# A change to a kernel

A Trainium2 kernel in Tile. Each change is traced through the code before it is run; then its result is given, and at the end why.

## The inputs

From the reference program:

~~~python
D_MODEL = 1024
BATCH = 1
SEQ = 1024
DEPTH = 1
N_MIXERS = 2
N_ATTN_LAYERS = (DEPTH + N_MIXERS - 1) // N_MIXERS
N_FOURIER_LAYERS = DEPTH // N_MIXERS
N_DIFF_HEADS = 8
DIFF_HEAD_DIM = D_MODEL // N_DIFF_HEADS // 2
DIFF_V_DIM = 2 * DIFF_HEAD_DIM
Q_BLOCK = 128
N_FOURIER_GROUPS = 4
FOURIER_GROUP_DIM = D_MODEL // N_FOURIER_GROUPS
N_EXPERT_GROUPS = 4
EXPERTS_PER_GROUP = 4
N_EXPERTS = N_EXPERT_GROUPS * EXPERTS_PER_GROUP
EXPERT_TOP_K = 2
D_EXPERT = D_MODEL // 2
N_ADA = 6
ADA_INIT_SCALE = 0.5
EPS = 1e-6
kernel_name = "hybrid_diffattn_fnet_hmoe_adaln"
_drawn_inputs = setup_inputs
def setup_inputs(seed: int = 0) -> dict:
    key = jax.random.key(seed)
    ks = jax.random.split(key, 24)
    D = D_MODEL
    def nrm(k, shape, scale):
        return jax.random.normal(k, shape, jnp.float32) * scale
    return {
        "x": nrm(ks[0], (BATCH, SEQ, D), 1.0),
        "c": nrm(ks[1], (BATCH, D), 1.0),
        "ada_w": nrm(ks[2], (DEPTH, D, N_ADA * D), ADA_INIT_SCALE * D ** -0.5),
        "ada_b": nrm(ks[3], (DEPTH, N_ADA * D), 0.02),
        "norm_mix": 1.0 + nrm(ks[4], (DEPTH, D), 0.02),
        "norm_ffn": 1.0 + nrm(ks[5], (DEPTH, D), 0.02),
        "attn_w_in": nrm(ks[6], (N_ATTN_LAYERS, D, 3 * D), D ** -0.5),
        "attn_lam_q1": nrm(ks[7], (N_ATTN_LAYERS, DIFF_HEAD_DIM), 0.1),
        "attn_lam_k1": nrm(ks[8], (N_ATTN_LAYERS, DIFF_HEAD_DIM), 0.1),
        "attn_lam_q2": nrm(ks[9], (N_ATTN_LAYERS, DIFF_HEAD_DIM), 0.1),
        "attn_lam_k2": nrm(ks[10], (N_ATTN_LAYERS, DIFF_HEAD_DIM), 0.1),
        "attn_subln": 1.0 + nrm(ks[11], (N_ATTN_LAYERS, DIFF_V_DIM), 0.02),
        "attn_w_out": nrm(ks[12], (N_ATTN_LAYERS, N_DIFF_HEADS * DIFF_V_DIM, D), (N_DIFF_HEADS * DIFF_V_DIM) ** -0.5),
        "fourier_w_in": nrm(ks[13], (N_FOURIER_LAYERS, D, D), D ** -0.5),
        "fourier_w_out": nrm(ks[14], (N_FOURIER_LAYERS, D, D), D ** -0.5),
        "router_group_w": nrm(ks[15], (DEPTH, D, N_EXPERT_GROUPS), D ** -0.5),
        "router_group_b": nrm(ks[16], (DEPTH, N_EXPERT_GROUPS), 0.01),
        "router_expert_w": nrm(ks[17], (DEPTH, D, N_EXPERT_GROUPS, EXPERTS_PER_GROUP), D ** -0.5),
        "router_expert_b": nrm(ks[18], (DEPTH, N_EXPERT_GROUPS, EXPERTS_PER_GROUP), 0.01),
        "expert_w_gate": nrm(ks[19], (DEPTH, N_EXPERTS, D, D_EXPERT), D ** -0.5),
        "expert_w_up": nrm(ks[20], (DEPTH, N_EXPERTS, D, D_EXPERT), D ** -0.5),
        "expert_w_down": nrm(ks[21], (DEPTH, N_EXPERTS, D_EXPERT, D), D_EXPERT ** -0.5),
        "norm_final": 1.0 + nrm(ks[22], (D,), 0.02),
    }
def setup_inputs(seed=0):
    import zlib
    import numpy as np
    out = dict(_drawn_inputs(seed))
    spreads = {}
    factors = {'norm_mix': 8.0,
     'norm_ffn': 5.288,
     'attn_lam_q1': 41.56,
     'attn_lam_k1': 60.744,
     'attn_lam_q2': 8.0,
     'attn_lam_k2': 8.0,
     'attn_subln': 7.882,
     'router_group_b': 8.0,
     'router_expert_b': 8.0,
     'norm_final': 8.038}
    for name, (base, spread) in spreads.items():
        noise = np.random.default_rng([zlib.crc32(name.encode()), seed]).standard_normal(out[name].shape)
        drawn = base * np.exp(spread * noise) if base else spread * noise
        out[name] = __import__('jax').numpy.asarray(drawn.astype(out[name].dtype))
    for name, factor in factors.items():
        out[name] = (out[name] * factor).astype(out[name].dtype)
    return out
~~~

## The kernel

This version passes the check below. Parts that the changes do not touch are left out, as marked.

~~~python
import concourse.bass as bass
import concourse.tile as tile
from concourse import mybir
F32 = mybir.dt.float32
F32R = mybir.dt.float32r
BF = mybir.dt.bfloat16
F16 = mybir.dt.float16
I32 = mybir.dt.int32
AF = mybir.ActivationFunctionType
OP = mybir.AluOpType
AX = mybir.AxisListType
PSUM = bass.MemoryType.PSUM
DRAM = bass.MemoryType.DRAM
P = 128
S = 1024
D = 1024
KT = D // P
TB = S // P
H = 8
DH = 64
G = 4
E = 4
NE = G * E
F = 512
EPS = 1e-6
LAM_INIT = 0.2
PAD_ROWS = P
def f(ap):
    return ap.bitcast(F32)
def build(tc, x, c, ada_w, ada_b, norm_mix, norm_ffn, w_in, lq1, lk1, lq2, lk2, subln, w_out,
# ... lines 31 to 37 left out
    def bcast(row):
        return row.to_broadcast([P, row.shape[-1]])
    const = tc.alloc_tile_pool(name="const", bufs=1)
    dram = tc.alloc_tile_pool(name="dram", bufs=1, space=DRAM)
    od = dram.tile([H, P, S], F32, name="od")
    h2d = dram.tile([S + PAD_ROWS, D], F32, name="h2d")
    accd = dram.tile([S + PAD_ROWS, D], F32, name="accd")
    modd = dram.tile([4, D], F32, name="modd")
# ... lines 46 to 48 left out
    ident = const.tile([P, P], F32, name="ident")
    epst = const.tile([P, 1], F32, name="epst")
    scol = const.tile([P, KT], F32, name="scol")
    shcol = const.tile([P, KT], F32, name="shcol")
    gcol = const.tile([P, 1], F32, name="gcol")
    nlam = const.tile([P, 1], F32, name="nlam")
    L = const.tile([P, TB, 20], F32, name="L")
    hpool = tc.alloc_tile_pool(name="hT", bufs=1)
    hH = hpool.tile([P, KT, S], F32R, name="hH", tag="hH")
    hL = hpool.tile([P, KT, S], F32R, name="hL", tag="hL")
    wpool = tc.alloc_tile_pool(name="w", bufs=2)
    WB = 2
    negd_pool = tc.alloc_tile_pool(name="negd", bufs=1)
    negd = negd_pool.tile([P, 1920], F16, name="negd")
    ones = negd_pool.tile([P, P], F32, name="ones")
    onesm = negd_pool.tile([P, P], F32, name="onesm")
    cols = negd_pool.tile([P, 40], F32, name="cols")
    ps = tc.alloc_tile_pool(name="ps", bufs=1, space=PSUM)
    st = tc.alloc_tile_pool(name="start", bufs=1)
    def ps_s():
        return ps.tile([P, S], F32, name="S", bufs=2)
    def ps_mm():
        return ps.tile([P, 512], F32, name="mm", bufs=2)
    def ps_tp():
        return ps.tile([P, 4, P], F32, name="tp")
    def ps_av():
        return ps.tile([P, 512], F32, name="av")
    LD = 16
    def ld_tile():
        return st.tile([P, D], F32, name="ld", bufs=LD)
    crow = st.tile([8, P], F32, name="crow")
    nc.sync.dma_start(crow, c.rearrange("b (k p) -> (b k) p", p=P))
    xb = []
    for t in range(TB):
        xt = ld_tile()
        nc.sync.dma_start(xt, x[t * P:(t + 1) * P])
        xb.append(xt)
    rows = st.tile([32, P], F32, name="rows")
    nc.scalar.dma_start(rows[0:8], norm_mix.rearrange("b (k p) -> (b k) p", p=P))
    nc.scalar.dma_start(rows[8:24], ada_b[:, 0:2 * D].rearrange("b (k p) -> (b k) p", p=P))
    nc.scalar.dma_start(rows[24:25], subln)
    NQ = 4
    QC = D // NQ
    KQ = KT // NQ
    adv = ada_w[:, 0:2 * D].rearrange("(k p) (j n) -> p k j n", p=P, j=2)
    aw = {}
    def load_aw(qt):
        for kh in range(0, KT, 2):
            a = ld_tile().rearrange("p (k j n) -> p k j n", k=2, j=2)
            for j in range(2):
                nc.sync.dma_start(a[:, :, j], adv[:, kh:kh + 2, j, qt * QC:(qt + 1) * QC])
            for i in range(2):
                aw[qt, kh + i] = a[:, i]
    Q, K, V = {}, {}, {}
    WS = {}
    def load_raw_w(h, m, raw=None):
        if raw is None:
            raw = wpool.tile([P, KT, P], F32, name="wraw", bufs=2)
        n0 = m * D + h * P
        nc.sync.dma_start(raw, w_in[:, :, n0:n0 + P])
        return raw
    def split_w(h, m, raw, pool=None, eng=nc.gpsimd):
        nb = 1 if pool else 2
        wh = (pool or wpool).tile([P, KT, P], F32R, name="wh", bufs=nb)
        wl = (pool or wpool).tile([P, KT, P], F32R, name="wl", bufs=nb)
        nc.scalar.copy(wh, raw)
        eng.tensor_tensor(wl, raw, f(wh), op=OP.subtract)
        WS[h, m] = (wh, wl)
    def load_split(h, m):
        split_w(h, m, load_raw_w(h, m))
# ... lines 119 to 121 left out
    idn = st.tile([P, P], F32, name="idn")
# ... lines 123 to 128 left out
    condc = const.tile([P, KT], F32, name="condc")
    cond = st.tile([P, KT], F32, name="cond")
# ... lines 131 to 134 left out
    xT = st.tile([P, KT, S], F32, name="xT")
    ss = st.tile([P, TB], F32, name="ss")
    rst = st.tile([P, TB], F32, name="rst")
    def square(t):
        nc.scalar.activation(ps_s(), xb[t], AF.Square, accum_out=ss[:, t:t + 1])
    def macc_step(qt, k):
        a = aw[qt, k]
        if k == 0:
            MA[qt] = st.tile([P, 2, QC], F32, name="macc", bufs=1)
            nc.vector.tensor_scalar(MA[qt], a, condc[:, 0:1], None, op0=OP.mult)
        else:
            nc.vector.scalar_tensor_tensor(MA[qt], a, condc[:, k:k + 1], MA[qt], op0=OP.mult, op1=OP.add)
    MA = {}
# ... lines 148 to 157 left out
    for t in range(TB):
# ... lines 159 to 164 left out
        for kk in range(2):
# ... lines 166 to 173 left out
            if t >= 6 and kk == 1:
                late.append((dst, pt))
            else:
                nc.vector.tensor_copy(dst, pt)
        if t == 3:
            pc = ps_av()
            nc.tensor.transpose(pc[:, 0:25], rows[0:25], ident[0:25, 0:25])
            nc.vector.tensor_copy(cols[:, 8:33], pc[:, 0:25])
    while late:
        nc.scalar.copy(*late.pop())
    for m in (1, 0):
# ... lines 185 to 188 left out
    def mod_quarter(qt):
# ... lines 190 to 207 left out
        for k in ks:
            eng = nc.gpsimd if k < 2 * KQ + 1 else nc.vector
            eng.tensor_tensor(hL[:, k], x2[k], f(hH[:, k]), op=OP.subtract)
    def chain_mm(pq, h, m, ch, k):
        wh, wl = WS[h, m]
        n = slice(ch * 512, (ch + 1) * 512)
        for i, (w, t) in enumerate(((wh, hH), (wh, hL), (wl, hH))):
            nc.tensor.matmul(pq, w[:, k], t[:, k, n], start=(k == 0 and i == 0), stop=(k == KT - 1 and i == 2))
            yield
    def quarter_chains(qt, ms, at=None):
        for k in range(qt * KQ, (qt + 1) * KQ):
            if at and k == qt * KQ + 1:
                at()
            for i in range(3):
                for m, ch in ms:
                    wh, wl = WS[0, m]
                    w, t = ((wh, hH), (wl, hH), (wh, hL))[i]
                    nc.tensor.matmul(chains[m, ch], w[:, k], t[:, k, ch * 512:(ch + 1) * 512],
                                     start=(k == 0 and i == 0), stop=(k == KT - 1 and i == 2))
# ... lines 227 to 233 left out
    for qt in range(NQ):
        if qt + 1 < NQ:
            quarter_chains(qt, order, lambda: mod_quarter(qt + 1))
        else:
            quarter_chains(qt, order[:3])
            quarter_chains(qt, order[3:])
    nc.vector.tensor_scalar(gcol, cols[:, 32:33], 1.0 - LAM_INIT, None, op0=OP.mult)
    lamv = st.tile([P, 4, DH], F32, name="lamv")
    for i, a in enumerate((lq1, lk1, lq2, lk2)):
        nc.sync.dma_start(lamv[:, i], bcast(a))
    lsum = st.tile([P, 2], F32, name="lsum")
    for i in range(2):
        lj = st.tile([P, DH], F32, name="lj")
# ... lines 247 to 251 left out
    zr = st.tile([P, 256], F32, name="zr")
# ... lines 253 to 257 left out
    at = tc.alloc_tile_pool(name="attn", bufs=1, reuse_waits="tile")
    at2 = tc.alloc_tile_pool(name="attn2", bufs=1, side="right", reuse_waits="tile")
    def evac_q(h, ch, pq):
        sc = DH ** -0.5 * 2.0 ** (h + 1)
        a = at.tile([P, 2, 512], F32R, name="Q", bufs=3)
        nc.scalar.activation(a[0:64, 0], pq[0:64], AF.Copy, scale=sc)
        nc.scalar.activation(a[64:128, 1], pq[64:128], AF.Copy, scale=sc)
        nc.vector.scalar_tensor_tensor(a[64:128, 0], pq[0:64], sc, f(a[0:64, 0]), op0=OP.mult, op1=OP.subtract)
        nc.vector.scalar_tensor_tensor(a[0:64, 1], pq[64:128], sc, f(a[64:128, 1]), op0=OP.mult, op1=OP.subtract)
        Q[h, ch] = a
    def evac_k(h, ch, pk):
        if ch == 0:
            K[h, 0] = at.tile([P, 3, S], F32R, name="K", bufs=2)
# ... lines 271 to 281 left out
    def evac_v(h, ch, pv):
        vt = at.tile([P, 512], F32, name="vt")
        nc.scalar.copy(vt, pv)
        return vt
    def finish_v(h, ch, vt):
        pt = ps_mm()
        for i in range(4):
            nc.tensor.transpose(pt[:, i * P:(i + 1) * P], vt[:, i * P:(i + 1) * P], ident)
            yield
        v = at.tile([P, 2, 512], F32R, name="V", bufs=4)
        nc.scalar.copy(v[:, 0], pt)
        nc.vector.tensor_tensor(v[:, 1], pt, f(v[:, 0]), op=OP.subtract)
        V[h, ch] = v
    def mm_gen(h, m, ch):
        pq = ps_mm()
        for k in range(KT):
            yield from chain_mm(pq, h, m, ch, k)
        return pq
# ... lines 300 to 325 left out
    def fill(n):
        while n > 0 and fill_q and fill_q[0][0] <= now[0]:
            try:
                next(fill_q[0][1])
                n -= 1
            except StopIteration:
                fill_q.pop(0)
    def until(d, key):
        while key not in d:
            fill(1)
    def qk(h, qb):
        ch, qo = divmod(qb, 4)
        until(K, (h, 1))
        until(Q, (h, ch))
# ... lines 340 to 354 left out
        for m in range(2):
            e = at2.tile([P, S], F32, name="E", bufs=4)
            mn = at2.tile([P, 1], F32, name="mn", bufs=4)
# ... lines 358 to 360 left out
            sm = at2.tile([P, 1], F32, name="sm", bufs=4)
            nc.scalar.activation(e, e, AF.Exp, bias=mn, scale=-1.0, accum_out=sm)
            r = at2.tile([P, 1], F32, name="r", bufs=4)
            nc.vector.reciprocal(r, sm)
            es.append(e)
            rs.append(r)
        r2 = at2.tile([P, 1], F32, name="r2", bufs=4)
        nc.scalar.activation(es[0], es[0], AF.Copy, scale=rs[0])
# ... lines 369 to 371 left out
    AT = {}
    def tr(h, qb, a, kk):
        if qb % 2 == 0 and kk == 0:
            AT[h, qb // 2] = (at2.tile([P, KT, 256], F32R, name="aH", bufs=2),
                              at2.tile([P, KT, 256], F32R, name="aL", bufs=2))
# ... lines 377 to 382 left out
        with tc.high_priority(offset=60):
            nc.scalar.copy(th[:, kk * 4:kk * 4 + 4, q], pt)
            nc.vector.tensor_tensor(tl[:, kk * 4:kk * 4 + 4, q], pt, f(th[:, kk * 4:kk * 4 + 4, q]), op=OP.subtract)
    def av(h, qp):
        until(V, (h, 0))
        until(V, (h, 1))
        th, tl = AT[h, qp]
        po = ps_av()
        o = po[:, 0:256]
        for k in range(KT):
            v = V[h, k // 4]
            vk = slice((k % 4) * P, (k % 4) * P + P)
            nc.tensor.matmul(o, v[:, 0, vk], th[:, k], start=(k == 0), stop=False)
            nc.tensor.matmul(o, v[:, 0, vk], tl[:, k], start=False, stop=False)
            nc.tensor.matmul(o, v[:, 1, vk], th[:, k], start=False, stop=(k == KT - 1))
        sq = at2.tile([P, 256], F32, name="sq", bufs=2)
        nc.scalar.activation(sq, o, AF.Square)
        return h, qp, po, sq
    def av_norm(h, qp, po, sq):
        o = po[:, 0:256]
        ms = po[:, 256:512]
        nc.tensor.matmul(ms, onesm, sq, start=True, stop=True)
        nc.scalar.activation(sq, ms, AF.Ln, bias=epst)
        nc.scalar.activation(sq, sq, AF.Exp, scale=-0.5)
        on = at2.tile([P, 256], F32, name="on", bufs=2)
        nc.vector.scalar_tensor_tensor(on, o, gcol, sq, op0=OP.mult, op1=OP.mult)
        nc.sync.dma_start(od[h, :, qp * 256:(qp + 1) * 256], on)
    def mod_gen():
        for j in range(8):
            c0 = 2 * D + j * 512
            acc = at2.tile([P, 512], F32, name="macc2")
            aws = []
            for k in range(KT):
                a = at2.tile([P, 512], F32, name="aw2", bufs=2)
# ... lines 417 to 422 left out
            bb = at2.tile([1, 512], F32, name="bb", tag="aw2", bufs=2)
# ... lines 424 to 428 left out
    A = {}
# ... lines 430 to 446 left out
    def post_consts():
        cst = at.tile([P, 3, D], F32, name="K", bufs=2)
        g1b, sh2b, s2b = (cst[:, i] for i in range(3))
        nfb = at.tile([P, D], F32, name="V", bufs=4)
        nc.sync.dma_start(g1b, bcast(modd[0:1]))
        nc.sync.dma_start(sh2b, bcast(modd[1:2]))
        nc.sync.dma_start(s2b, bcast(modd[2:3]))
        nc.sync.dma_start(nfb, bcast(norm_ffn))
        nc.vector.scalar_tensor_tensor(s2b, s2b, 1.0, nfb, op0=OP.add, op1=OP.mult)
        return g1b, sh2b, s2b
    def router_bias():
        srow = at2.tile([8, P], F32, name="srow", tag="on", bufs=2)
# ... lines 459 to 461 left out
        shc = at2.tile([P, KT], F32, name="shc", tag="sq", bufs=2)
        nc.vector.tensor_copy(shc, pt[:, 0:8])
        sw = at2.tile([P, KT, 20], F32, name="sw", tag="on", bufs=2)
# ... lines 465 to 469 left out
    WO = []
    def load_wo(h):
        if not WO:
            WO.append(hpool.tile([P, H, D], F32R, name="woH", tag="hH"))
            WO.append(hpool.tile([P, H, D], F32R, name="woL", tag="hL"))
        wr = wpool.tile([P, D], F32, name="wraw", bufs=2)
        nc.sync.dma_start(wr, w_out[:, h])
        nc.scalar.copy(WO[0][:, h], wr)
        nc.gpsimd.tensor_tensor(WO[1][:, h], wr, f(WO[0][:, h]), op=OP.subtract)
    def post_gen(cst):
        g1b, sh2b, s2b = cst
        st = {}
        def load(t):
            tk = slice(t * P, (t + 1) * P)
            orw = wpool.tile([P, H, P], F32, name="wraw", bufs=2)
            nc.sync.dma_start(orw, od.rearrange("h p t -> p h t")[:, :, tk])
            oH = wpool.tile([P, H, P], F32R, name="wh", bufs=2)
            oL = wpool.tile([P, H, P], F32R, name="wl", bufs=2)
            nc.scalar.copy(oH, orw)
            nc.vector.tensor_tensor(oL, orw, f(oH), op=OP.subtract)
            st[t] = [oH, oL]
        def chunk(t, n):
# ... lines 492 to 494 left out
            for h in range(H):
                for s, (w, wt) in enumerate(((oH, WO[0]), (oH, WO[1]), (oL, WO[0]))):
                    nc.tensor.matmul(py, w[:, h], wt[:, h, ns], start=(h == 0 and s == 0), stop=(h == H - 1 and s == 2))
                    yield
# ... lines 499 to 509 left out
        def trans(t, kk, pt=None):
            a = st[t][2]
            if kk == 0:
                st[t].append(at.tile([P, KT, P], F32, name="Q", bufs=3))
            h2T = st[t][6]
            if pt is None:
                pt = ps_tp() if kk == 0 else ps_av().rearrange("p (a b) -> p a b", b=P)
            for i in range(4):
                k = kk * 4 + i
                nc.tensor.transpose(pt[:, i], a[:, k * P:(k + 1) * P], ident)
                yield
            nc.scalar.copy(h2T[:, kk * 4:kk * 4 + 4], pt)
        def write_h2(t):
            a, rst = st[t][2], st[t][5]
            nc.vector.scalar_tensor_tensor(a, a, rst, sh2b, op0=OP.mult, op1=OP.add)
            nc.sync.dma_start(h2d[t * P:(t + 1) * P], a)
        def router(t, ks, pl):
            h2T = st[t][6]
            for k in ks:
                nc.tensor.matmul(pl, h2T[:, k], wr20[:, k], start=(k == 0), stop=(k == KT - 1))
                yield
            if k == KT - 1:
                nc.vector.scalar_tensor_tensor(L[:, t], pl, st[t][5], br20, op0=OP.mult, op1=OP.add)
        def pl_tp():
            return ps_tp().rearrange("p a b -> p (a b)")[:, 0:20]
        load(0)
        for t in range(TB):
            if t + 1 < TB:
                while now[0] < 7 * 8 + 2 * ((t + 1) // 2) + 4 and now[0] < 64:
                    yield
                load(t + 1)
            tg, nb = ("V", 4) if t % 2 else ("Q", 3)
            xt = at.tile([P, D], F32, name="xt", tag="V", bufs=4)
            nc.sync.dma_start(xt, x[t * P:(t + 1) * P])
            st[t] += [at.tile([P, D], F32, name="hrow", tag=tg, bufs=nb), xt,
                      const.tile([P, 2], F32, name="s2", bufs=2), const.tile([P, 1], F32, name="r2", bufs=2)]
# ... lines 546 to 576 left out
    wr20 = negd_pool.tile([P, KT, 20], F32, name="wr20")
    nc.sync.dma_start(wr20[:, :, 0:4], rgw[0].rearrange("(k p) g -> p k g", p=P))
    nc.sync.dma_start(wr20[:, :, 4:20], rew[0].rearrange("(k p) g e -> p k (g e)", p=P))
    br20 = negd_pool.tile([P, 20], F32, name="br20")
# ... lines 581 to 583 left out
    for h in range(1, H):
        fill_q.append(((h - 1) * 8 + (h > 1), gens.get(h) or qkv_gen(h)))
    mods = mod_gen()
    pend = None
    norm_pend = None
    for i, (h, qb) in enumerate(seq):
        now[0] = i
        if h == H - 1 and qb == 2:
            until(Q, (h, 1))
        if h == H - 1 and qb in (2, 3):
            for j in range(4):
                load_wo((qb - 2) * 4 + j)
            if qb == 3:
                cst = post_consts()
                fill_q.append((7 * 8 + 4, post_gen(cst)))
        if i + 1 < len(seq):
            A[seq[i + 1]] = qk(*seq[i + 1])
        fill(4)
# ... lines 602 to 610 left out
        tr(h, qb, A[h, qb], 1)
        fill(5)
        if i >= 2:
            for _ in range(2 if i % 4 == 0 else 1):
                next(mods, None)
        if qb % 2 == 1:
            pend = (h, qb // 2)
    WP = {}
    NP = 12
    NSLOT = 16
    HP = 100
    NRAW = 8
    NEARLY = 3
    PLO = (2, 3)
    CNT = 62
    XPH = (70, 84)
    SMM = 92
    NARM = 2
    GAT = 198
    M2 = 64
    PRV = (60, 72, 84, 100, 106, 200, 201, 201)
    PRV2 = (90, 96, 102, 200, 200, 201, 201, 201)
    FIN = (-1, 92, 201)
    SPL = (0, 0, 0, 0, 10, 20, 30, 40, 80, 90, 300, 300)
    RAW = {}
    def load_raw(e, i):
        raw = mwr.tile([P, 1024], F32, name="wraw", bufs=NRAW)
        if i < 8:
            src = (wg if i % 2 == 0 else wu)[0, e].rearrange("(k p) n -> p k n", p=P)
            hf, kk = i // 4, (i // 2) % 2
            nc.sync.dma_start(raw.rearrange("p (k n) -> p k n", k=4),
                              src[:, kk * 4:kk * 4 + 4, hf * 256:hf * 256 + 256])
        else:
            nc.sync.dma_start(raw, wd[0, e, (i - 8) * P:(i - 7) * P])
        RAW[e, i] = raw
    nslot = [0]
    def slot_tiles():
        pool, nb = (mwr, NEARLY) if nslot[0] % NSLOT < NEARLY else (mw, NSLOT - NEARLY)
        nslot[0] += 1
        return [pool.tile([P, 1024], F32R, name=n, bufs=nb) for n in ("whi", "wlo")]
    def split_hi(e, i):
        if (e, i) not in WP:
            WP[e, i] = slot_tiles()
        nc.scalar.copy(WP[e, i][0], RAW[e, i])
    def split_lo(e, i, eng=None):
        high, low = WP[e, i]
        eng = eng or (nc.gpsimd if i in ((6, 7) if e == NE - 1 else PLO) else nc.vector)
        eng.tensor_tensor(low, RAW[e, i], f(high), op=OP.subtract)
    def split_piece(e, i):
        split_hi(e, i)
        split_lo(e, i)
    nraw, nsplit = [0], [0]
    def raw_to(n):
        while nraw[0] < min(n, NE * NP):
            load_raw(*divmod(nraw[0], NP))
            nraw[0] += 1
    def split_to(n, done=0):
        while nsplit[0] < min(n, NE * NP):
            if done == 0:
                split_piece(*divmod(nsplit[0], NP))
            nsplit[0] += 1
            raw_to(nsplit[0] + NRAW)
    now[0] = 64
    fill(6)
    norm_pend = av(*pend)
    fill(12)
    av_norm(*norm_pend)
    at2.release()
    mwr = tc.alloc_tile_pool(name="moewr", bufs=1, side="right", reuse_waits="tile")
    raw_to(NRAW)
    for i in range(NEARLY):
        split_hi(0, i)
        split_lo(0, i, nc.gpsimd)
    nsplit[0] = NEARLY
    raw_to(NRAW + NEARLY)
    fill(1 << 30)
    at.release()
    ps.release()
    negd_pool.release()
    wpool.release()
    hpool.release()
    mp = tc.alloc_tile_pool(name="moe", bufs=1, reuse_waits="tile")
    mps = tc.alloc_tile_pool(name="moep", bufs=1, space=PSUM, reuse_waits="tile")
    mw = tc.alloc_tile_pool(name="moew", bufs=1, reuse_waits="tile")
    iop = mp.tile([P, P], F32, name="iop", tag="xa")
    nc.gpsimd.iota(iop, pattern=[[1, P]], base=0, channel_multiplier=-1, allow_small_or_imprecise_dtypes=True)
    scr2 = mp.tile([P, D], F32, name="scr2", tag="xb")
    ut = scr2[:, 256:320].bitcast(BF)
# ... lines 699 to 701 left out
    io1 = mp.tile([P, P + M2], BF, name="io1")
    nc.gpsimd.iota(io1, pattern=[[1, P + M2]], base=1, channel_multiplier=0, allow_small_or_imprecise_dtypes=True)
    pri = mp.tile([P, 4], F32, name="pri")
    nc.gpsimd.iota(pri, pattern=[[-1, 4]], base=4, channel_multiplier=0, allow_small_or_imprecise_dtypes=True)
    pj = mp.tile([P, 1], F32, name="pj")
    nc.gpsimd.iota(pj, pattern=[[0, 1]], base=S, channel_multiplier=1, allow_small_or_imprecise_dtypes=True)
    njn = mp.tile([P, 1], F32, name="njn")
    nc.gpsimd.iota(njn, pattern=[[0, 1]], base=0, channel_multiplier=-1, allow_small_or_imprecise_dtypes=True)
    g2b = mp.tile([P, D], F32, name="g2b")
    nc.scalar.dma_start(g2b, bcast(modd[3:4]))
    mhalf = mp.tile([P, 1], F32, name="mhalf")
    nc.gpsimd.memset(mhalf, -0.5)
    v = nc.vector
    scr = mp.tile([P, D], F32, name="scr", tag="yo")
    used = [0]
    def rtile(n, *shape, dt=F32):
# ... lines 718 to 724 left out
        if dt != F32:
            a = a.bitcast(dt)
        if len(shape) == 1:
            return a
        names = ["d%d" % i for i in range(len(shape))]
        return a.rearrange("p (%s) -> p %s" % (" ".join(names), " ".join(names)),
                           **{k: d for k, d in zip(names[1:], shape[1:])})
    prib = pri[:, None, :].to_broadcast([P, TB, 4])
    def first_max(name, src, mx):
        v.tensor_reduce(mx, src, axis=AX.X, op=OP.max)
        o = rtile(name, TB, 4)
        wm = rtile(name + "w", TB)
        v.tensor_tensor(o, src, mx[:, :, None].to_broadcast([P, TB, 4]), op=OP.is_equal)
        yield o
        v.tensor_tensor(o, o, prib, op=OP.mult)
        v.tensor_reduce(wm, o, axis=AX.X, op=OP.max)
        yield
        v.tensor_tensor(o, o, wm[:, :, None].to_broadcast([P, TB, 4]), op=OP.is_equal)
        yield
    aux = mp.tile([P, TB, NE, 6], BF, name="aux")
    ti = scr2[:, 0:P].rearrange("p (t e) -> p t e", t=TB)
    nc.gpsimd.iota(ti, pattern=[[0, TB], [0, NE]], base=0, channel_multiplier=1,
                   allow_small_or_imprecise_dtypes=True)
    nc.gpsimd.tensor_copy(aux[:, :, :, 0], ti)
    ti2 = scr2[:, P:2 * P].rearrange("p (t e) -> p t e", t=TB)
    nc.gpsimd.iota(ti2, pattern=[[P, TB], [0, NE]], base=-S, channel_multiplier=0,
                   allow_small_or_imprecise_dtypes=True)
    nc.gpsimd.tensor_copy(aux[:, :, :, 1], ti2)
# ... lines 753 to 790 left out
    v.tensor_scalar(w1, d2, 1.0, None, op0=OP.add)
    mkb = rtile("mkb", TB, NE, dt=BF)
    v.tensor_tensor(mkb.rearrange("p t (g e) -> p t g e", g=G), oGb, t4[:, :, None, :].to_broadcast([P, TB, G, E]),
                    op=OP.mult)
    ppos = mps.tile([P, TB, NE], F32, name="idx")
    nc.tensor.matmul(ppos, ut, mkb, start=True, stop=False)
    for t in range(TB - 1):
        nc.tensor.matmul(ppos[:, t + 1:], ob, mkb[:, t:t + 1].to_broadcast([P, TB - 1 - t, NE]),
                         start=False, stop=(t == TB - 2))
    v.reciprocal(w1, w1)
    v.tensor_tensor(w1, w1, gw, op=OP.mult)
    v.tensor_tensor(d2, d2, w1, op=OP.mult)
    pos1 = mp.tile([P, TB, NE], F32, name="pos1")
    v.scalar_tensor_tensor(pos1, ppos, 1.0, mkb, op0=OP.add, op1=OP.mult)
    pcnt = mps.tile([P, NE], F32, name="idx")
    for t in range(TB):
        nc.tensor.matmul(pcnt, ob, mkb[:, t], start=(t == 0), stop=(t == TB - 1))
    cnt = mp.tile([P, NE], I32, name="cnt")
    gates = rtile("gates", TB, G, E)
    gr = gates.rearrange("p t g e -> p t (g e)")
    def gate_parts():
        ew = rtile("ew", TB, E)
        v.tensor_tensor(ew, o1, w1[:, :, None].to_broadcast([P, TB, E]), op=OP.mult)
        v.tensor_tensor(t4, o2, d2[:, :, None].to_broadcast([P, TB, E]), op=OP.mult)
        v.tensor_tensor(ew, ew, t4, op=OP.add)
        v.tensor_tensor(gates, oGb, ew[:, :, None, :].to_broadcast([P, TB, G, E]), op=OP.mult)
        for i in range(3):
            v.tensor_copy(aux[:, :, :, 3 + i], gr)
            if i < 2:
                v.tensor_tensor(gr, gr, aux[:, :, :, 3 + i], op=OP.subtract)
    def slots(e, nb, base=None, eng=nc.gpsimd):
        n = P + M2 if nb == 2 else P
        if base is None:
            oh = mp.tile([P, TB, n], BF, name="oh")
        else:
            oh = mp.tile([P, TB, n], BF, name="ohl", tag="hs")
        if base is None:
            for t in range(TB):
                eng.tensor_scalar(oh[:, t, :n], io1[:, :n], pos1[:, t, e:e + 1], None, op0=OP.is_equal)
        else:
            for t in range(TB):
                v.tensor_scalar(oh[:, t, :n], io1[:, :n], base, pos1[:, t, e:e + 1], op0=OP.add, op1=OP.is_equal)
        return oh
    def slots_mm(e, nb, oh):
        g = nc.gpsimd
        pi = mps.tile([P, 2, 6], F32, name="idx")
        for b in range(nb):
            m = M2 if b else P
            for t in range(TB):
                nc.tensor.matmul(pi[:m, b], oh[:, t, b * P:b * P + m], aux[:, t, e], start=(t == 0), stop=(t == TB - 1))
        ax = mp.tile([P, 2, 6], F32, name="ax", bufs=2)
        if nb == 2:
            g.memset(ax[M2:, 1], 0.0)
            nc.scalar.copy(ax[:M2, 1], pi[:M2, 1])
        nc.scalar.copy(ax[:, 0], pi[:, 0])
        tt = mp.tile([P, 2, 4], F32, name="tt", bufs=4)
        idx = mp.tile([P, 2], I32, name="ix", bufs=4)
        g.tensor_scalar(tt[:, :nb, 0], ax[:, :nb, 2], njn, pj, op0=OP.mult, op1=OP.add)
        g.tensor_tensor(tt[:, :nb, 1], ax[:, :nb, 0], ax[:, :nb, 1], op=OP.add)
        g.tensor_tensor(tt[:, :nb, 2], tt[:, :nb, 0], tt[:, :nb, 1], op=OP.add)
        g.tensor_copy(idx[:, :nb], tt[:, :nb, 2])
        g.tensor_tensor(tt[:, :nb, 2], ax[:, :nb, 3], ax[:, :nb, 4], op=OP.add)
        g.tensor_tensor(tt[:, :nb, 3], tt[:, :nb, 2], ax[:, :nb, 5], op=OP.add)
        return idx, tt
    def gather(idx, b, tag, xg=None):
        if xg is None:
            xg = mp.tile([P, D], F32, name="xg" + tag, tag=tag)
        m = M2 if b else P
        nc.gpsimd.indirect_dma_start(out=xg[:m], out_offset=None, in_=h2d,
                                     in_offset=bass.IndirectOffsetOnAxis(ap=idx[:m, b:b + 1], axis=0))
        return xg
    def xpose(xg, XT=None):
        if XT is None:
            XT = mp.tile([P, 2, KT, P], F32R, name="XT", bufs=2)
        for kk in range(2):
            pt = mps.tile([P, 4, P], F32, name="xt", bufs=2)
            for i in range(4):
                k = kk * 4 + i
                nc.tensor.transpose(pt[:, i], xg[:, k * P:(k + 1) * P], ident)
                yield
            r = slice(kk * 4, kk * 4 + 4)
            with tc.high_priority(offset=HP):
                nc.scalar.copy(XT[:, 0, r], pt)
                v.tensor_tensor(XT[:, 1, r], pt, f(XT[:, 0, r]), op=OP.subtract)
        return XT
    def small_pe(xg):
        pt = mps.tile([P, KT, M2], F32, name="xt", bufs=2)
        for k in range(KT):
            nc.tensor.transpose(pt[:, k], xg[:M2, k * P:(k + 1) * P], ident[:M2, :M2])
        return pt
    def small_evac(pt, XT):
        for k in range(0, KT, 4):
            nc.scalar.copy(XT[:, 0, k:k + 4, 0:M2], pt[:, k:k + 4])
            v.tensor_tensor(XT[:, 0, k:k + 4, M2:], pt[:, k:k + 4], f(XT[:, 0, k:k + 4, 0:M2]), op=OP.subtract)
    def run(g):
        try:
            while True:
                next(g)
        except StopIteration as r:
            return r.value
    PB = []
    nfin, yo14, ix14, ss14, jk = [None], [None], [None], [None], [None]
    def acc_rows(ix, xc):
        nc.gpsimd.indirect_dma_start(out=xc, out_offset=None, in_=accd,
                                     in_offset=bass.IndirectOffsetOnAxis(ap=ix, axis=0))
        return xc
    def out_rows(ix, o):
        nc.gpsimd.indirect_dma_start(out=out, out_offset=bass.IndirectOffsetOnAxis(ap=ix, axis=0),
                                     in_=o, in_offset=None, bounds_check=S - 1, oob_is_err=False)
    def rstd_of(ss, R=P):
        nc.gpsimd.tensor_scalar(ss[:, 0:1], ss[:, 0:1], 1.0 / D, EPS, op0=OP.mult, op1=OP.add)
        nc.gpsimd.tensor_tensor(ss[:, 1:2], ss[:, 0:1], mhalf[:R], op=OP.pow)
        return ss[:, 1:2]
    def ss_tile():
        return mp.tile([P, 2], F32, name="ss", bufs=8)
    def finish14(step=None):
        xc, yo = PB[3], yo14[0]
        if step in (0, None):
            nc.gpsimd.tensor_tensor(xc, xc, yo, op=OP.add)
        if step in (1, None):
            ss14[0] = ss_tile()
            nc.scalar.activation(yo, xc, AF.Square, accum_out=ss14[0][:, 0:1])
            rstd_of(ss14[0])
        if step in (2, None):
            v.scalar_tensor_tensor(xc, xc, ss14[0][:, 1:2], nfin[0], op0=OP.mult, op1=OP.mult)
            out_rows(ix14[0], xc)
# ... lines 917 to 932 left out
    def norm_load(t, p):
        nc.sync.dma_start(p, accd[t * P:(t + 1) * P])
    def norm_sum(t, p):
        SS[t] = ss_tile()
        nc.scalar.activation(jk[0], p, AF.Square, accum_out=SS[t][:, 0:1])
        rstd_of(SS[t])
    def norm_store(t, p):
        v.scalar_tensor_tensor(p, p, SS[t][:, 1:2], nfin[0], op0=OP.mult, op1=OP.mult)
        nc.sync.dma_start(out[t * P:(t + 1) * P], p)
    SS = {}
    TERMS = {P: ((0, 0), (0, 1), (1, 0)), M2: ((0, 0), (0, 1))}
    def gu(e, XT, hf, R, tag="gu"):
        pg = mps.tile([P, 2, 256], F32, name="gu", tag=tag, bufs=2 if tag == "gu" else 1)
        for k in range(KT):
            for xi, wi in TERMS[R]:
                for i in range(2):
                    yield
                    w = WP[e, hf * 4 + (k // 4) * 2 + i][wi].rearrange("p (k n) -> p k n", k=4)
                    nc.tensor.matmul(pg[:, i], XT[:, xi, k], w[:, k % 4], start=(k == 0 and xi == 0 and wi == 0 and i == 0),
                                     stop=(k == KT - 1 and (xi, wi) == TERMS[R][-1] and i == 1), skip_group_check=True)
        return pg
    def gate(pg, g, R, lo=None):
        sl = mp.tile([P, 256], F32, name="sl")
        if R == M2:
            lo = lo[:R].rearrange("p (i n) -> p i n", i=2)
            nc.scalar.copy(lo, pg[R:])
            v.tensor_tensor(lo, lo, pg[:R], op=OP.add)
            pg = lo
        nc.scalar.activation(sl[:R], pg[:R, 0], AF.Silu)
        v.scalar_tensor_tensor(sl[:R], sl[:R], g[:R], pg[:R, 1], op0=OP.mult, op1=OP.mult)
        return sl
    def hid(sl, R, name="hid", bufs=2):
        ph = mps.tile([P, 2, P], F32, name="tp")
        for i in range(2):
            nc.tensor.transpose(ph[:, i, :R], sl[:R, i * P:(i + 1) * P], ident[:R, :R])
        hT = mp.tile([P, 2, 2, P], F32R, name=name, bufs=bufs)
        hi, lo = (hT[:, 0, :, :R], hT[:, 0, :, R:]) if R == M2 else (hT[:, 0], hT[:, 1])
        nc.scalar.copy(hi, ph[:, :, :R])
        v.tensor_tensor(lo, ph[:, :, :R], f(hi), op=OP.subtract)
        return hT
    def down(e, py, hf, hT, R, ns=(0, 1)):
        terms = [(i, xi, wi) for i in range(2) for xi, wi in TERMS[R]]
        terms.sort(key=lambda t: t[1])
        for n in ns:
            for j, (i, xi, wi) in enumerate(terms):
                yield
                nc.tensor.matmul(py[n], hT[:, xi, i], WP[e, 8 + hf * 2 + i][wi][:, n * 512:(n + 1) * 512],
                                 start=(hf == 0 and j == 0), stop=(hf == 1 and j == len(terms) - 1), skip_group_check=True)
    def take(g, n):
        for _ in range(n):
            next(g, None)
    def fold(py, yo, n):
        r = slice(n * 512, (n + 1) * 512)
        nc.scalar.copy(yo[:M2, r], py[n][M2:])
        v.tensor_tensor(yo[:M2, r], yo[:M2, r], py[n][:M2], op=OP.add)
    def scatter_add(ix, yo):
        nc.gpsimd.indirect_dma_start(out=accd, out_offset=bass.IndirectOffsetOnAxis(ap=ix, axis=0),
                                     in_=yo, in_offset=None, compute_op=OP.add)
    def over_tiles(e):
        if e == NE - 2:
            return PB[0], PB[1]
        if e == NE - 1:
            return [mwr.tile([P, D], F32, name="wraw", bufs=NRAW) for _ in range(2)]
        return None, mp.tile([P, D], F32, name="yo")
    def over_finish(e, ix, R, xc, yo):
        if e < NE - 1:
            scatter_add(ix[:R], yo[:R])
        if e >= NE - 2:
            xc, yo = xc[:R], yo[:R]
            v.tensor_tensor(xc, xc, yo, op=OP.add)
            sq = ss_tile()[:R]
            nc.scalar.activation(yo, xc, AF.Square, accum_out=sq[:, 0:1])
            r = rstd_of(sq, R)
            v.scalar_tensor_tensor(xc, xc, r, nfin[0][:R], op0=OP.mult, op1=OP.mult)
            out_rows(ix[:R], xc)
    def over_block(e, XT, ix, g, R, lo=None):
        xc, yo = over_tiles(e)
        if xc is not None:
            acc_rows(ix[:R], xc[:R])
        py = [mps.tile([P, 512], F32, name="py%d" % n, tag="xt", bufs=2) for n in range(2)]
# ... lines 1013 to 1023 left out
    def over_loop(e, XT, n):
        tc.no_sync_barrier()
        with tc.If(n > P + M2):
            v.memset(bs, float(P + M2))
            with tc.For_i(P + M2, n, P):
                ix, tx = slots_mm(e, 1, slots(e, 1, base=bs))
                xl = XG[e, 1]
                gather(ix, 0, None, xl)
                over_block(e, run(xpose(xl, XT)), ix[:, 0:1], tx[:, 0, 3:4], P)
                v.tensor_scalar(bs, bs, float(P), None, op0=OP.add)
    def block(e, XT, idx, tt, hooks):
        count = [0]
        ix = idx[:, 0:1]
        xc = []
        last = e == NE - 1
        if e >= NE - 2:
            hooks = hooks + [(62, lambda: xc.append(acc_rows(ix, PB[3] if not last else mp.tile([P, D], F32, name="xc", tag="xa"))))]
        hooks = sorted(hooks, key=lambda hk: hk[0])
        py = [mps.tile([P, 512], F32, name="py%d" % i) for i in range(2)]
        def upto(c):
            while hooks and hooks[0][0] <= c:
                hooks.pop(0)[1]()
        def go(g, n=1 << 30):
            try:
                for _ in range(n):
                    next(g)
                    upto(count[0])
                    count[0] += 1
            except StopIteration as r:
                return r.value
        s0 = gate(go(gu(e, XT, 0, P)), tt[:, 0, 3:4], P)
        g1 = gu(e, XT, 1, P)
        go(g1, 20)
        h0 = hid(s0, P)
        pg1 = go(g1)
        if last:
            s1 = gate(pg1, tt[:, 0, 3:4], P)
            go(down(e, py, 0, h0, P))
            h1 = hid(s1, P)
            nc.scalar.preload_act_table_set("natural_log_exp_and_others")
            upto(1 << 30)
            run(down(e, py, 1, h1, P))
            finish15(ix, py, mp.tile([P, D], F32, name="yo"), xc[0])
        else:
            upto(199)
        n = cnts[e]
        nx = [divmod(j, NP) for j in range(nsplit[0], nsplit[0] + (0 if last else NARM))]
        for j in nx:
            WP[j] = slot_tiles()
        def splits():
            for j in nx:
                split_hi(*j)
                split_lo(*j)
        tc.no_sync_barrier()
        with tc.If(n > P) as arm:
            pt = small_pe(XG[e, 1])
            g = tt[:, 1, 3:4]
            xs = XG[e, 1]
            if last:
                small_evac(pt, XT)
                over_block(e, XT, idx[:, 1:2], g, M2, xs)
            else:
                oxc, oyo = over_tiles(e)
                if oxc is not None:
                    acc_rows(idx[:M2, 1:2], oxc[:M2])
                s1 = gate(pg1, tt[:, 0, 3:4], P)
# ... lines 1090 to 1094 left out
                spy = [mps.tile([P, 512], F32, name="spy%d" % n, tag="xt", bufs=2) for n in range(2)]
# ... lines 1096 to 1111 left out
                nc.gpsimd.tensor_tensor(oyo[:M2], oyo[:M2], g2b[:M2], op=OP.mult)
                over_finish(e, idx[:, 1:2], M2, oxc, oyo)
            over_loop(e, XT, n)
        if last:
            return
        with arm.Else():
            s1 = gate(pg1, tt[:, 0, 3:4], P)
            d = down(e, py, 0, h0, P)
            take(d, 7)
            h1 = hid(s1, P)
            splits()
            run(d)
            run(down(e, py, 1, h1, P))
        split_to(nsplit[0] + NARM, done=NARM)
        if e < NE - 2:
            for j in range(nsplit[0], nsplit[0] + 2):
                split_hi(*divmod(j, NP))
        yo = yo14[0] if e == NE - 2 else mp.tile([P, D], F32, name="yo")
        v.tensor_tensor(yo[:, 0:512], py[0], g2b[:, 0:512], op=OP.mult)
        nc.scalar.copy(yo[:, 512:1024], py[1])
        if e < NE - 2:
            for j in range(nsplit[0], nsplit[0] + 2):
                split_lo(*divmod(j, NP))
            split_to(nsplit[0] + 2, done=2)
        nc.gpsimd.tensor_tensor(yo[:, 512:1024], yo[:, 512:1024], g2b[:, 512:1024], op=OP.mult)
        scatter_add(ix, yo)
        if e == NE - 2:
            nc.gpsimd.tensor_copy(ix14[0], ix)
        upto(1 << 30)
    oh = slots(0, 2, eng=v)
    v.tensor_copy(cnt, pcnt)
    gate_parts()
    ns = {0: slots_mm(0, 2, oh)}
    XG = {(0, 0): gather(ns[0][0], 0, "xa"), (0, 1): gather(ns[0][0], 1, "xb")}
    oh = slots(1, 2, eng=v)
    for i in range(NEARLY, NRAW):
        split_hi(0, i)
    for i in range(NEARLY, NRAW):
        split_lo(0, i)
    nsplit[0] = NRAW
    raw_to(2 * NRAW)
    XT = run(xpose(XG[0, 0]))
    ns[1] = slots_mm(1, 2, oh)
    XG[1, 0] = gather(ns[1][0], 0, "xa")
    split_to(NP)
    bs = mp.tile([P, 1], F32, name="bs")
    cnts = {}
    for e in range(NE):
        idx, tt = ns[e]
        def load_cnt(e=e):
            cnts[e] = nc.values_load(cnt[0:1, e:e + 1], min_val=0, max_val=S)
        hooks = [(CNT, load_cnt)]
        if e + 1 < NE:
            xp = [None]
            def xpose_half(e=e, xp=xp):
                if xp[0] is None:
                    xp[0] = xpose(XG[e + 1, 0])
                    for _ in range(4):
                        next(xp[0])
                else:
                    xp[0] = run(xp[0])
            hooks += [(XPH[0], xpose_half), (XPH[1], xpose_half)]
        if e + 2 < NE:
            oh = slots(e + 2, 2)
            def smm(e=e, oh=oh):
                ns[e + 2] = slots_mm(e + 2, 2, oh)
            def gat(e=e):
                XG[e + 2, 0] = gather(ns[e + 2][0], 0, "xa")
            hooks += [(SMM, smm), (GAT, gat)]
        s0 = nsplit[0]
        for j in range(NP if e == NE - 1 else 8):
            n = NP * e + NSLOT - NP + j + 1
            hooks.append((SPL[j], lambda n=n: split_to(n)))
        if e == NE - 2:
            nfin[0] = mp.tile([P, D], F32, name="nfin", tag="oh")
            nc.sync.dma_start(nfin[0], bcast(norm_final.rearrange("(b n) -> b n", b=1)))
            yo14[0] = jk[0] = mp.tile([P, D], F32, name="yo14", tag="yo")
            ix14[0] = mp.tile([P, 1], I32, name="ix14")
            def loads():
                PB.extend(f(a) for _ in range(2) for a in slot_tiles())
                for t in range(3):
                    norm_load(t, PB[t])
            hooks.append((51, loads))
            for t in range(3):
                hooks.append((PRV[t], lambda t=t: norm_sum(t, PB[t])))
                hooks.append((PRV[t], lambda t=t: norm_store(t, PB[t])))
        if e == NE - 1:
            def loads():
                for t in range(3):
                    norm_load(3 + t, PB[t])
                for t in range(2):
                    PB.append(mwr.tile([P, D], F32, name="wraw", bufs=NRAW))
                    norm_load(6 + t, PB[4 + t])
                jk[0] = mwr.tile([P, D], F32, name="wraw", bufs=NRAW)
            hooks.append((48, loads))
            for i in range(3):
                hooks.append((FIN[i], lambda i=i: finish14(i)))
            for t in range(3, TB):
                hooks.append((PRV[t], lambda t=t: norm_sum(t, PB[t - 3 if t < 6 else t - 2])))
                hooks.append((PRV2[t], lambda t=t: norm_store(t, PB[t - 3 if t < 6 else t - 2])))
        block(e, XT, idx, tt, hooks)
        if e + 1 < NE:
            XG[e + 1, 1] = gather(ns[e + 1][0], 1, "xb")
            XT = xp[0]
# ... lines 1216 to 1223 left out
_INS = ["x", "c", "ada_w", "ada_b", "norm_mix", "norm_ffn", "attn_w_in", "attn_lam_q1", "attn_lam_k1",
        "attn_lam_q2", "attn_lam_k2", "attn_subln", "attn_w_out", "router_group_w", "router_group_b",
        "router_expert_w", "router_expert_b", "expert_w_gate", "expert_w_up", "expert_w_down", "norm_final"]
def kernel(**inputs):
# ... lines 1228 to 1232 left out
    for name in _INS:
        a = np.ascontiguousarray(inputs[name])
        arrays["in_" + name] = a
        args.append(nc.dram_tensor("in_" + name, a.shape, mybir.dt.from_np(a.dtype), kind="ExternalInput").ap())
    o = nc.dram_tensor("out_0", (1, S, D), F32, kind="ExternalOutput").ap()
# ... lines 1238 to 1242 left out
~~~

## The check

Each version is built for the chip and then run in the instruction-level simulator with its race detector on. The run must end, and the outputs must be finite and agree with the reference within bounds. A version can fail by a data race, a semaphore race, a deadlock, NaN or inf, wrong values, a read of memory that it has not written, or a refusal by the build. The simulator fills memory that was never written with NaN and refuses most reads of bytes that still belong to an earlier tile. Tile gives a tile its slot at its first write; tiles of one tag take their slots in the order in which the code first writes them, while other ready work may be reordered; a deadlock over slots is found when the kernel is built. The race detector takes semaphore waits and drains, with what follows from them, as order. Queue order serves between TensorE's matmuls and transposes, except in the row-tile case below; on another engine it does not order a compute instruction's write after an earlier compute instruction's read, whatever the distance. It also counts as data races, when nothing orders them, two engines on one PSUM bank and 32-partition quadrant, reads included; two matmuls from different row tiles of one tiling mode into one bank and quadrant; and two Pool instructions in which different Q7 cores both read or both write the same 16 partitions, the cores being counted from each operand's start partition. A wait on an engine's compute instruction covers its earlier compute instructions. Most reads of SBUF or PSUM bytes last written under another tensor's name are refused, padding included.

## Change 1, to the kernel above

~~~diff
--- before.py
+++ after.py
@@ -621,9 +621,8 @@
     HP = 100
     NRAW = 8
     NEARLY = 3
-    PLO = (2, 3)
     CNT = 62
-    XPH = (70, 84)
+    XPH = (74, 86)
     SMM = 92
     NARM = 2
     GAT = 198
@@ -631,7 +630,6 @@
     PRV = (60, 72, 84, 100, 106, 200, 201, 201)
     PRV2 = (90, 96, 102, 200, 200, 201, 201, 201)
     FIN = (-1, 92, 201)
-    SPL = (0, 0, 0, 0, 10, 20, 30, 40, 80, 90, 300, 300)
     RAW = {}
     def load_raw(e, i):
         raw = mwr.tile([P, 1024], F32, name="wraw", bufs=NRAW)
@@ -648,28 +646,37 @@
         pool, nb = (mwr, NEARLY) if nslot[0] % NSLOT < NEARLY else (mw, NSLOT - NEARLY)
         nslot[0] += 1
         return [pool.tile([P, 1024], F32R, name=n, bufs=nb) for n in ("whi", "wlo")]
+    def slots_to(n):
+        while nheld[0] < n:
+            WP[divmod(nheld[0], NP)] = slot_tiles()
+            nheld[0] += 1
     def split_hi(e, i):
-        if (e, i) not in WP:
-            WP[e, i] = slot_tiles()
+        slots_to(e * NP + i + 1)
         nc.scalar.copy(WP[e, i][0], RAW[e, i])
     def split_lo(e, i, eng=None):
         high, low = WP[e, i]
-        eng = eng or (nc.gpsimd if i in ((6, 7) if e == NE - 1 else PLO) else nc.vector)
+        eng = eng or (nc.gpsimd if i in PLO else nc.vector)
         eng.tensor_tensor(low, RAW[e, i], f(high), op=OP.subtract)
     def split_piece(e, i):
         split_hi(e, i)
         split_lo(e, i)
-    nraw, nsplit = [0], [0]
+    nraw, nsplit, nheld = [0], [0], [0]
+    PLO = (3, 10)
+    SPL = [(0, split_hi, 4), (0, split_lo, 4), (0, split_hi, 5), (0, split_lo, 5), (2, split_hi, 6), (3, split_hi, 7),
+           (30, split_lo, 6), (50, split_hi, 10), (51, split_lo, 10), (52, split_lo, 7), (54, split_hi, 11), (69, split_hi, 8),
+           (69, split_lo, 8), (72, split_hi, 9), (76, split_lo, 9), (80, split_lo, 11)]
+    SPL15 = (0, 0, 0, 0, 0, 0, 40, 50, 60, 70)
     def raw_to(n):
         while nraw[0] < min(n, NE * NP):
             load_raw(*divmod(nraw[0], NP))
             nraw[0] += 1
-    def split_to(n, done=0):
+    def split_to(n):
         while nsplit[0] < min(n, NE * NP):
-            if done == 0:
-                split_piece(*divmod(nsplit[0], NP))
-            nsplit[0] += 1
-            raw_to(nsplit[0] + NRAW)
+            split_piece(*divmod(nsplit[0], NP))
+            split_done(1)
+    def split_done(n):
+        nsplit[0] += n
+        raw_to(nsplit[0] + NRAW)
     now[0] = 64
     fill(6)
     norm_pend = av(*pend)
@@ -681,8 +688,7 @@
     for i in range(NEARLY):
         split_hi(0, i)
         split_lo(0, i, nc.gpsimd)
-    nsplit[0] = NEARLY
-    raw_to(NRAW + NEARLY)
+    split_done(NEARLY)
     fill(1 << 30)
     at.release()
     ps.release()
@@ -1068,8 +1074,7 @@
             upto(199)
         n = cnts[e]
         nx = [divmod(j, NP) for j in range(nsplit[0], nsplit[0] + (0 if last else NARM))]
-        for j in nx:
-            WP[j] = slot_tiles()
+        slots_to(nsplit[0] + len(nx))
         def splits():
             for j in nx:
                 split_hi(*j)
@@ -1122,17 +1127,16 @@
             splits()
             run(d)
             run(down(e, py, 1, h1, P))
-        split_to(nsplit[0] + NARM, done=NARM)
-        if e < NE - 2:
-            for j in range(nsplit[0], nsplit[0] + 2):
-                split_hi(*divmod(j, NP))
+        split_done(NARM)
+        nx = [divmod(j, NP) for j in range(nsplit[0], nsplit[0] + (2 if e < NE - 2 else 0))]
+        for j in nx:
+            split_hi(*j)
         yo = yo14[0] if e == NE - 2 else mp.tile([P, D], F32, name="yo")
         v.tensor_tensor(yo[:, 0:512], py[0], g2b[:, 0:512], op=OP.mult)
         nc.scalar.copy(yo[:, 512:1024], py[1])
-        if e < NE - 2:
-            for j in range(nsplit[0], nsplit[0] + 2):
-                split_lo(*divmod(j, NP))
-            split_to(nsplit[0] + 2, done=2)
+        for j in nx:
+            split_lo(*j)
+        split_done(len(nx))
         nc.gpsimd.tensor_tensor(yo[:, 512:1024], yo[:, 512:1024], g2b[:, 512:1024], op=OP.mult)
         scatter_add(ix, yo)
         if e == NE - 2:
@@ -1148,8 +1152,7 @@
         split_hi(0, i)
     for i in range(NEARLY, NRAW):
         split_lo(0, i)
-    nsplit[0] = NRAW
-    raw_to(2 * NRAW)
+    split_done(NRAW - NEARLY)
     XT = run(xpose(XG[0, 0]))
     ns[1] = slots_mm(1, 2, oh)
     XG[1, 0] = gather(ns[1][0], 0, "xa")
@@ -1178,10 +1181,13 @@
             def gat(e=e):
                 XG[e + 2, 0] = gather(ns[e + 2][0], 0, "xa")
             hooks += [(SMM, smm), (GAT, gat)]
-        s0 = nsplit[0]
-        for j in range(NP if e == NE - 1 else 8):
-            n = NP * e + NSLOT - NP + j + 1
-            hooks.append((SPL[j], lambda n=n: split_to(n)))
+        if e < NE - 1:
+            for c, what, i in SPL:
+                hooks.append((c, lambda e=e, i=i, what=what: what(e, i)))
+            hooks.append((SPL[-1][0], lambda: split_done(8)))
+        else:
+            for j, c in enumerate(SPL15):
+                hooks.append((c, lambda n=NP * e + 3 + j: split_to(n)))
         if e == NE - 2:
             nfin[0] = mp.tile([P, D], F32, name="nfin", tag="oh")
             nc.sync.dma_start(nfin[0], bcast(norm_final.rearrange("(b n) -> b n", b=1)))
~~~

### Trace

1. Hunks in order.
 - Constants: `PLO` and `SPL` move; `XPH` goes from (70, 84) to (74, 86).
 - `slots_to` and `nheld` take whi/wlo tiles in piece order; `split_hi` calls it.
 - `split_lo` chooses Pool for pieces 3 and 10.
 - `SPL` becomes a list of (count, half, piece); `SPL15` serves the last expert; `split_to` loses `done`; `split_done(n)` advances `nsplit` and loads raws.
 - Prologue: two counter settings become `split_done` calls.
 - `block`: `slots_to(nsplit[0] + len(nx))` and `split_done` around the arm pieces and the two tail pieces.
 - Expert loop: for `e < NE - 1`, every `SPL` entry is hooked as `what(e, i)`, with one `split_done(8)` at count 80; expert 15 uses `split_to`.

2. Do the `XPH` counts still run in order? `xpose_half` runs at 74, then 86. The two `gu` calls give 2 × 48 = 96 yields, so both fire before `upto(199)`, and `SMM` = 92 still follows them. This closes.

3. Is the new Pool operand legal? `eng.tensor_tensor(low, RAW[e, i], f(high), op=OP.subtract)` reads and writes SBUF only. The Trainium skill's GPSIMD page forbids PSUM, and none is used. The input tiles come from `mwr`, and the `whi`/`wlo` tiles from `mwr` or `mw`. Piece 3's low half was on Pool already, except in expert 15. This closes.

4. Does `slots_to` give the same pool order as before? `nslot` and `nheld` advance together. Pieces 0..2 use `mwr`, 3..15 use `mw`, 16..18 use `mwr`. With `nheld` = 3 before `mw` exists, the next call comes after `mw = tc.alloc_tile_pool(...)`. The order of the tile() calls is the piece order, as intended. For a later expert entering at the intended 12e + 4, `SPL` writes the highs in the order 4, 5, 6, 7, 10, 11, 8, 9. First writes follow that code order and Tile hands out slots by it, so a plain permutation is not itself a fault.

5. Prologue counters, by hand. `split_done(NEARLY)` gives nsplit = 3 and raws 0..10. `split_done(NRAW - NEARLY)` gives nsplit = 8 and raws to 15. The unchanged `split_to(NP)` before the loop then splits pieces 8..11, so nsplit = 12 and raws 0..19 are requested. Thus expert 0 enters its block wholly split, with `nheld` = 12.

6. What did the old hooks do at e = 0? They had n = 12·0 + 16 − 12 + j + 1 = 5..12, and `while nsplit[0] < min(n, ...)` made all eight empty. The arm and tail then split pieces 12, 13, 14, 15, reaching nsplit = 16 = 12·1 + 4, the entry state for expert 1.

7. What do the new hooks do at e = 0? The condition is only `if e < NE - 1`, so 0 is included. `what(0, 4)` through `what(0, 11)` run with no test of `nsplit`. `slots_to(5)` is empty as `nheld` is 12, but `nc.scalar.copy(WP[e, i][0], RAW[e, i])` reads raw 4 again. Raw 12 was already requested over that ring of 8. With a slot given at first write, the late reader may keep raw 4 alive and merely delay raw 12, so this re-read alone need not return other bytes. A rewritten high carries the same values.

8. The counter is the larger matter. At count 80 `split_done(8)` turns nsplit from 12 into 20, and raws 20..27 are requested. Pieces 12..19, that is (1,0)..(1,7), are counted as split although nothing has written them.

9. End of block 0: `nx = [divmod(j, NP) for j in range(20, 22)]` gives (1,8) and (1,9). `slots_to(22)` creates the names `WP[1,0]`..`WP[1,9]`, but creating a tile writes nothing. The arm's printed `Else` calls `splits()` for (1,8), (1,9); the lines of the other arm are partly left out, but its `splits` also covers only `nx`. The tail splits (1,10) and (1,11). nsplit ends at 24 instead of 16.

10. Could block 1 write the missing pieces before use? Its `SPL` hooks name pieces 4..11 only. Nothing printed calls `split_hi(1, 0)` to `split_hi(1, 3)`: the arm and tail in block 1 start from nsplit = 32, that is (2,8). Meanwhile `gu(1, XT, 0, P)` takes `w = WP[e, hf * 4 + (k // 4) * 2 + i][wi]`, which is `WP[1,0][0]` and `WP[1,1][0]` at k = 0 and `WP[1,2]`, `WP[1,3]` at k = 4. The first matmul of expert 1 therefore reads a tile with no write.

11. Middle and last trips. Expert 2 enters with 36 = 12·2 + 12, so the same hole, pieces (e,0)..(e,3), repeats up to expert 14. The offset never heals, since each block before expert 14 adds 8 + 2 + 2.

12. Is there an earlier fault in slots? Raw 24, requested in block 0 by `split_done(8)`, may have to wait for the slot of raw 16, which is (1,4), and its reader comes in block 1, after `tc.no_sync_barrier()` and the `If`. If that barrier keeps the earlier load ahead of everything later, the load waits for a slot freed only afterwards, which would be a build-time cycle. The printed lines do not show how strictly the barrier binds, so this stays possible, not certain. Raws 20..23 only need raws 12..15, which have no readers.

13. Weighing: the unwritten `WP[1,0]` read in `gu(1, ...)` is certain on every schedule and follows from `split_to(NP)` together with unguarded `SPL` hooks at e = 0. The raw-slot cycle is a possible earlier meeting. NaN in the output would only be a consequence of the read. The forecast is a failure by reading memory never written, with deadlock as second choice.

Verdict before the run: it reads memory that it has not written, or goes out of bounds (chance of passing: 3 in 100).

### Result

The version deadlocked.

~~~text
DeadlockException: Deadlock detected!
Tile wraw_7487 (needed by I-7488, InstDMACopy from kernel.py::639) is waiting for a slot of tag 'wraw' (without tag= or offset=, a tile's tag is its name) of pool 'moewr' (bufs=8); all of that tag's slots are held by wraw_7320, wraw_7326, wraw_7332, wraw_7338, wraw_7479, wraw_7481, wraw_7483, wraw_7485.
If the tiles on a line above must be live at the same time, raise bufs= for their tag or give some of them another tag.
  line 1244, in kernel: with tile.TileContext(nc) as tc:
~~~

## Trying a fix

Step 12 found it. Line 639 is the gate/up load; by code order and number spacing, `wraw_7487` is likely raw 24, `wraw_7320` to `wraw_7338` raws 16 to 19, `wraw_7479` to `wraw_7485` raws 20 to 23. Expert 0 must skip the unguarded `SPL` hooks and `split_done(8)`.

~~~diff
--- before.py
+++ after.py
@@ -1182,5 +1182,5 @@
                 XG[e + 2, 0] = gather(ns[e + 2][0], 0, "xa")
             hooks += [(SMM, smm), (GAT, gat)]
-        if e < NE - 1:
+        if 0 < e < NE - 1:
             for c, what, i in SPL:
                 hooks.append((c, lambda e=e, i=i, what=what: what(e, i)))
~~~

Expert 0 now takes the `split_to` branch, whose targets 3 to 12 are empty at `nsplit` = 12. Arm and tail give 16, so experts 1 to 13 enter at 12e + 4 and expert 14 leaves 182, where `SPL15` starts. Raws 20 to 23 follow the splits of 12 to 15, and pieces (1,0) to (1,3) are written. A risk remains in expert 14, where `PB` takes slots before piece 11; the printed count fits 13. Chance of passing: 85 in 100.

The patched version passed the check.

The run confirms the guard: the build completes and the outputs agree, though it was not run on a chip. This cures the miscount; expert 0 loses only redundant splits, and its `SPL15` calls are empty. "Expert 0 must skip" is too strong: by the code, a prologue that stops at `nsplit` = 4 would also let its hooks count rightly. That was not run, and the slots in expert 14 were not tested apart.

## Why change 1 failed

The deciding rule is Tile's release of slots: a tile frees its slot only after its readers, so a load into a full tag cannot go ahead of the reader that frees one. Before the change, `while nsplit[0] < min(n, NE * NP)` made expert 0's hooks empty, so the counter that drives `raw_to` moved only with pieces really split.

The trace in hindsight. Steps 7 to 11 found the miscounted pieces, and step 12 found the very load. Step 12 then left the cycle "possible, not certain", and step 13 put the unwritten `WP[1,0]` read first. That order was the misjudgement: the check finds slot deadlocks while building, and this load stands in block 0, ahead of block 1, which reads `WP[1,0]`.

Step 12 should have counted live tiles: raws 16..19 awaiting block 1, raws 20..23 awaiting block 0's arm and tail and then block 1's hooks, which read them again, eight against `NRAW = 8`, with raw 24 ninth and traced ahead of `tc.no_sync_barrier()`. How strictly that barrier binds is not spelled out in print, but its place between the load and the reader that would free a slot made the build cycle the likelier first failure.

The unwritten read of step 10 was never reached, since the build stopped at the deadlock. The patched version lacks it: expert 0's arm and tail split pieces 12..15. In the `If` arm the call of `splits()` would fall in lines left out, so for that arm the split of pieces 12 and 13 is not shown in print.

Step 4's "`nslot` and `nheld` advance together" is not true throughout: in block 14 `loads` calls `slot_tiles()` twice, which moves `nslot` alone. The patched version does the same and passed, so this decided nothing.

To carry over. When split hooks advance a prefetch counter unconditionally, run the first trip with the prologue's counter value and count the raw tiles still awaiting readers against `bufs`. If the next load is traced before a barrier and the reader that frees its slot after it, rank the build-time deadlock ahead of any bad read that only the simulator meets.
